# A change to a kernel

A Trainium2 kernel in raw Bass. Each change is traced through the code before it is run; then its result is given, and at the end why.

## The inputs

From the reference program:

~~~python
D_MODEL = 1024
BATCH = 1
SEQ = 256
DEPTH = 1
HEAD_DIM = 64
SCALE = HEAD_DIM ** -0.5
NEG_INF = -1e30
EPS = 1e-6
A_GROUPS = ((128, 1), (512, 4), (2048, 16))
A_HEADS_PER_GROUP = 4
A_HEADS = A_HEADS_PER_GROUP * len(A_GROUPS)
A_WIDTH = A_HEADS * HEAD_DIM
A_OUT = A_HEADS_PER_GROUP * HEAD_DIM
A_BLOCK = max(w // d for w, d in A_GROUPS)
LRU_WIDTH = D_MODEL // 2
LRU_BLOCKS = 8
LRU_BLOCK_DIM = LRU_WIDTH // LRU_BLOCKS
CONV_WIDTH = 4
LRU_C = 8.0
C_HEADS = 8
C_WIDTH = C_HEADS * HEAD_DIM
MOBA_BLOCK = 256
MOBA_TOPK = 3
MOBA_Q_CHUNK = 32
REL_BUCKETS = 32
REL_MAX_DIST = 2048
REL_HEADS = A_HEADS + C_HEADS
FFN_HIDDEN = -(-8 * D_MODEL // (3 * 256)) * 256
IN_SIZES = (A_WIDTH, A_WIDTH, A_WIDTH, LRU_WIDTH, LRU_WIDTH, C_WIDTH, C_WIDTH, C_WIDTH, 3 * D_MODEL)
IN_COLS = sum(IN_SIZES)
DEPTH_2 = 2
ROPE_THETA = 10000.0
Q_BLOCK = 128
A_HEADS_2 = 8
A_KV_HEADS = 2
A_WINDOW = 128
B_HEADS = 4
IDX_HEADS = 4
IDX_DIM = 64
IDX_TOPK_MAX = 256
C_HEADS_2 = 4
C_NOPE = 64
def setup_inputs(seed=0):
    out = dict(first_inputs(seed))
    for name, value in second_inputs(seed + 1).items():
        if name != "x":
            out[name + "_2"] = value
    return out
def setup_inputs(seed=0):
    import zlib
    import numpy as np
    out = dict(_drawn_inputs(seed))
    spreads = {}
    factors = {'lru_ba': 8.0,
     'lru_bx': 6.514,
     'attn_sinks_2': 5.63,
     'c_q_norm_g_2': 4.216,
     'c_kv_norm_g_2': 8.0}
    for name, (base, spread) in spreads.items():
        noise = np.random.default_rng([zlib.crc32(name.encode()), seed]).standard_normal(out[name].shape)
        drawn = base * np.exp(spread * noise) if base else spread * noise
        out[name] = jnp.asarray(drawn.astype(out[name].dtype))
    for name, factor in factors.items():
        out[name] = (out[name] * factor).astype(out[name].dtype)
    return out
~~~

## The kernel

This version passes the check below. Parts that the changes do not touch are left out, as marked.

~~~python
import math
from contextlib import ExitStack
import numpy as np
import concourse.bass as bass
from concourse import mybir
F32 = mybir.dt.float32
F32R = mybir.dt.float32r
ALU = mybir.AluOpType
ACT = mybir.ActivationFunctionType
AX = mybir.AxisListType
P = 128
S = 256
TT = S // P
D = 1024
# ... lines 15 to 30 left out
N_EXP, D_EXP = 16, 256
# ... lines 32 to 39 left out
TW = 2048
# ... lines 41 to 80 left out
        order.extend((kind, e, part) for part in range(parts_of(kind, e)))
# ... lines 82 to 102 left out
PAIR_ORDER = [key for key in RAW_ORDER if key[0] in "PQ"]
MOE_AT = {key: n for n, key in enumerate(MOE_ORDER)}
FIRST_LOOP = MOE_AT["B", 0, 1] + 1
RAW = 6
def moe_tile(l, kind, e, part=0):
# ... lines 108 to 112 left out
def raw_sequence():
    at, pair_at = {}, {}
    seq = []
    def add(slot, transfers, table, n):
        table[n] = len(seq)
        seq.append((slot, transfers, table is pair_at, n))
# ... lines 119 to 124 left out
        for i, (kind, e, part) in enumerate(RAW_ORDER):
            if kind in "PQ":
                add(i % RAW, 4 if kind == "P" else 2, pair_at, pair_tile(l, kind, e, part))
# ... lines 128 to 132 left out
def landed_at(i):
    return 16 * sum(transfers for slot, transfers, pair, n in RAW_SEQ[:i + 1] if slot == RAW_SEQ[i][0])
# ... lines 135 to 148 left out
OUT_BANK = (0, 6)
WARM = {0: 2, 1: 3, 9: 1, 10: 1, 11: 1, 12: 2}
def rel_bucket(dist):
    max_exact = REL_BUCKETS // 2
    d = np.maximum(dist, 0)
    df = np.maximum(d, 1).astype(np.float32)
    large = max_exact + (np.log(df / np.float32(max_exact)) / np.float32(math.log(REL_MAX / max_exact))
# ... lines 156 to 162 stand in the diff
    c = np.zeros((P, C_ALL), np.float32)
    c[:, C_ID:C_ID + P] = np.eye(P)
    delta = np.arange(P)[:, None] + P - np.arange(S)[None, :]
    c[:, C_MC:C_MC + S] = np.where(delta >= 0, 0, NEG)
    c[:, C_MA:C_MA + S] = np.where((delta >= 0) & (delta < 128), 0, NEG)
    pos = np.arange(S).astype(np.float32)
    for dim, cc, ss in ((64, C_CC, C_SS), (32, C_CC16, C_SS16)):
        inv = (1.0 / (10000.0 ** (np.arange(0, dim, 2, dtype=np.float32) / np.float32(dim)))).astype(np.float32)
        ang = pos[:, None] * inv[None, :]
# ... lines 172 to 184 stand in the diff
    for g, d in enumerate(DILATIONS):
        oh[REL_BUCKETS + g] = np.where((dist >= 0) & (dist % d == 0) & (dist <= N_BACK * d), 0, NEG)
    oh[REL_BUCKETS + 3] = np.where(dist >= 0, 0, NEG)
    ind = np.zeros((4, A_HEADS + C_HEADS), np.float32)
    for h in range(A_HEADS):
        ind[h // A_PER, h] = 1
    ind[3, A_HEADS:] = 1
    return {"shape_consts": c, "shape_buckets": oh, "shape_groups": ind}
def spread(ap, at, n):
    dims = [list(x) for x in ap.ap]
    dims.insert(at, [0, n])
    return bass.AP(ap.tensor, ap.offset, dims)
# ... lines 197 to 214 left out
def build(nc, I, out):
    with ExitStack() as ctx:
# ... lines 217 to 220 left out
        ps = ctx.enter_context(nc.psum_tensor("ps", [P, 8, 512], F32))
        def banks(a, b):
            return ps[:, a:b, :].rearrange("p a b -> p (a b)")
        raw = sb("raw", [P, 3, TW])
        whi = sb("whi", [P, 3, TW], F32R)
        wlo = sb("wlo", [P, 3, TW], F32R)
# ... lines 227 to 232 left out
        x_tok = sb("x_tok", [P, TT, D])
        cst = sb("cst", [P, C_ALL])
# ... lines 235 to 242 left out
        def carve(at, *shape):
            n = int(np.prod(shape))
            assert at + n <= arena_w
            v = arena[:, at:at + n]
            if len(shape) == 2:
                return v.rearrange("p (a b) -> p a b", a=shape[0])
            if len(shape) == 3:
                return v.rearrange("p (a b c) -> p a b c", a=shape[0], b=shape[1])
            return v
# ... lines 252 to 280 left out
        o0 = N_EXP * S
# ... lines 282 to 306 left out
        xg_hi = moe_r[:, 0:KD * SLOTS].rearrange("p (k s) -> p k s", k=KD)
        xg_lo = moe_r[:, KD * SLOTS:2 * KD * SLOTS].rearrange("p (k s) -> p k s", k=KD)
        m0 = o1 + 5376
        put = moe_r[:, m0:m0 + TT * SLOTS].rearrange("p (t s) -> p t s", t=TT)
        put_t = moe_r[:, m0 + 1280:m0 + 2048].rearrange("p (s t) -> p s t", s=3)
        hidden_pairs = carve(m0 + 768, 2, 2, P)
        xg_pairs = carve(m0 + 2048, KD, 64)
        g4_both = moe_r[:, m0 + 2560:m0 + 2576].rearrange("p (t k) -> p t k", t=TT)
# ... lines 315 to 335 stand in the diff
        inside = carve(m1 + 436, TT)
        raw_more = [carve(m1 + 440, TW), carve(2 * KD * SLOTS, TW), carve(2 * KD * SLOTS + TW, TW)]
        def raw_of(c, v=0):
            if isinstance(v, int) and raw_slot(c + 3 * v) >= 3:
                return raw_more[raw_slot(c + 3 * v) - 3]
            return raw[:, raw_slot(c + 3 * v) if isinstance(v, int) else c % 3, :]
        def raw_pair(n):
            return raw_more[pair_slot(n) - 3] if pair_slot(n) >= 3 else raw[:, pair_slot(n), :]
        xt_hi, xt_lo = (x[:, 0:8, :].rearrange("p a b -> p (a b)").rearrange("p (t d) -> p t d", t=TT) for x in (mix_hi, mix_lo))
        def by_rows(x, t):
            return x[:, t, :].rearrange("p (h j d) -> p h j d", h=2, j=4)
        def by_fours(x, t):
            return x[:, t, :].rearrange("p (h d j) -> p h j d", h=2, j=4)
# ... lines 349 to 358 left out
        def tiny(n):
# ... lines 360 to 363 left out
        st = tiny(24).rearrange("p (a b) -> p a b", a=2)
        mv = tiny(4).rearrange("p (a b) -> p a b", a=2)
        var = tiny(2)
        rstd = tiny(2)
        mhalf = tiny(4)
        negm = tiny(16).rearrange("p (a b) -> p a b", a=4)
        den = tiny(16).rearrange("p (a b) -> p a b", a=4)
        esink = tiny(16).rearrange("p (a b) -> p a b", a=4)
        rden = tiny(16).rearrange("p (a b) -> p a b", a=4)
        sinks = tiny(8)
        nsink = tiny(8)
        best = tiny(8)
        wi = tiny(8).rearrange("p (a b) -> p a b", a=2)
        cst4 = tiny(24).rearrange("p (a b) -> p a b", a=4)
        cvar = tiny(4)
        crstd = tiny(4)
        rbias = tiny(16)
        rt = [tiny(32).rearrange("p (a b) -> p a b", a=2) for _ in range(3)]
        rs = tiny(4)
# ... lines 383 to 385 left out
        bd_a = cst[:, 128:640].rearrange("p (c e) -> p c e", c=LC)
        bd_x = cst[:, 640:1152].rearrange("p (c e) -> p c e", c=LC)
# ... lines 388 to 401 left out
        tr_full, tr_hi, tr_lo = sem("tr_full"), sem("tr_hi"), sem("tr_lo")
# ... lines 403 to 433 left out
        rt_full, rt_exp, sc_turned, one_ready, counted, ord_ready, put_ready = (
            sem("rt_full"), sem("rt_exp"), sem("sc_turned"), sem("one_ready"), sem("counted"), sem("ord_ready"), sem("put_ready"))
        xt_h, xt_l, xg_full, xg_h, xg_l = sem("xt_h"), sem("xt_l"), sem("xg_full"), sem("xg_h"), sem("xg_l")
# ... lines 437 to 522 left out
        def _(sp):
            def room(i):
                pair, n = raw_user(i)
                if pair:
                    sp.wait_ge(pair_used, n + 1)
                elif n >= 0:
                    sp.wait_ge(hi_made, n + 1)
                    sp.wait_ge(lo_made, n + 1)
            def load(c, v, n, src):
                if not isinstance(v, int):
                    apart(sp, hi_made, v * 3 + (c - 2))
                    sp.wait_ge(lo_made, v * 3 + (c - 2))
# ... lines 535 to 539 left out
                sp.dma_start(d, src).then_inc(raw_in[raw_slot(c + 3 * v) if isinstance(v, int) else c % 3], 16)
            w_in = I["w_in"][0].rearrange("(k p) c -> p k c", p=P)
            for t in range(TT):
                sp.dma_start(x_tok[:, t, :], I["x"][0, t * P:(t + 1) * P, :]).then_inc(x_in[t], 16)
            for n, tile in enumerate(COL_TILES):
                load(n, 0, TW, w_in[:, :, tile * 256:(tile + 1) * 256])
            load(T_PA, 0, TW, I["p_a"][0].rearrange("(k p) c -> p k c", p=P))
            for j in range(2):
                load(T_PB + j, 0, TW, I["p_b"][0].rearrange("(k p) c -> p k c", p=P)[:, :, j * 512:(j + 1) * 512])
            for j in range(2):
                load(T_PC + j, 0, TW, I["p_c"][0].rearrange("(k p) c -> p k c", p=P)[:, :, j * 512:(j + 1) * 512])
            for j in range(4):
                load(T_WO + j, 0, TW, I["w_out"][0].rearrange("(a k p) c -> a p k c", k=2, p=P)[j])
            w_gu = I["w_gu"][0].rearrange("(k p) c -> p k c", p=P)
            w_dn = I["w_down"][0].rearrange("(a k p) c -> a p k c", k=2, p=P)
            load(T_FFN, 0, TW, w_gu[:, :, 0:256])
            load(T_FFN + 1, 0, TW, w_gu[:, :, FFN:FFN + 256])
            with sp.Fori(1, FFN_E) as e:
                load(T_FFN - 1, e, TW, w_gu[:, :, bass.ds(e * 256, 256)])
                load(T_FFN, e, TW, w_gu[:, :, bass.ds(e * 256 + FFN, 256)])
                load(T_FFN + 1, e, TW, w_dn[e - 1])
            load(T_FFN + 3 * FFN_E - 1, 0, TW, w_dn[FFN_E - 1])
# ... lines 562 to 567 left out
            def load_gate_up(n, row, k0, kk):
                room(RAW_AT[n])
                for i, w in enumerate(w_gate_up):
                    d = raw_of(n)[:, i * kk * 256:(i + 1) * kk * 256].rearrange("p (k c) -> p k c", k=kk)
                    sp.dma_start(d, w[row][:, k0 // 4, k0 % 4:k0 % 4 + kk, :]).then_inc(raw_in[raw_slot(n)], 16)
            for l in range(LAYERS):
# ... lines 574 to 578 left out
                for i, (j, c0, bank) in enumerate(L_SINGLES):
                    load(t0 + j, 0, TW, w_in2[l, :, :, c0:c0 + 256])
                    if i == 0:
                        load(t0 + J_UKV, 0, 512, I["w_ukv_2"][l])
                for j in range(4):
                    load(t0 + J_WO + j, 0, TW, w_o2[l * 4 + j])
                load(t0 + J_RT, 0, 128, w_rt)
                sp.wait_ge(o_ready, l * U_PER + (U_L0 + U_PER))
                if l == 0:
                    sp.dma_start(g_fin, rows_of(I["g_final"])).then_inc(g_in, 16)
                sp.dma_start(ln_g, rows_of(I["ln1_g_2"][l])).then_inc(gln_in, 16)
                sp.dma_start(ln_b, rows_of(I["ln1_b_2"][l])).then_inc(gln_in, 16)
                sp.wait_ge(tok_ready, l * 8 + 4)
                sp.dma_start(ln_g, rows_of(I["ln2_g_2"][l])).then_inc(gln_in, 16)
                sp.dma_start(ln_b, rows_of(I["ln2_b_2"][l])).then_inc(gln_in, 16)
                sp.wait_ge(ord_ready, l + 1)
                first = {}
# ... lines 596 to 602 stand in the diff
                    kk = 4 // parts_of(kind, e)
                    for part in range(parts_of(kind, e)):
                        load_gate_up(moe_tile(l, kind, e, part), row(e), 4 * half + kk * part, kk)
                def down(e):
                    c = D // parts_of("D", e)
                    for part in range(parts_of("D", e)):
                        load(moe_tile(l, "D", e, part), 0, 2 * c, w_d[row(e)][:, :, part * c:(part + 1) * c])
                def pair_in(x, i):
                    n = pair_tile(l, "P", x, i)
                    room(PAIR_AT[n])
                    for b in range(2):
                        for j, w in enumerate(w_gate_up):
                            d = raw_pair(n)[:, (2 * b + j) * 512:(2 * b + j + 1) * 512].rearrange("p (k c) -> p k c", k=2)
                            sp.dma_start(d, w[row(12 + 2 * x + b)][:, i // 2, i % 2 * 2:i % 2 * 2 + 2, :]).then_inc(raw_in[pair_slot(n)], 16)
                def pair_out(x, half):
                    n = pair_tile(l, "Q", x, half)
                    room(PAIR_AT[n])
                    for b in range(2):
                        d = raw_pair(n)[:, b * 1024:(b + 1) * 1024].rearrange("p (c d) -> p c d", c=2)
                        sp.dma_start(d, w_d[row(12 + 2 * x + b)][:, :, half * 512:half * 512 + 512]).then_inc(raw_in[pair_slot(n)], 16)
# ... lines 623 to 638 left out
            sp.wait_ge(tok_ready, 8 * LAYERS - 2)
            sp.dma_start(rows[:, 0, :], x_tok[:, 0, :]).then_inc(out_done, 16)
            for half in range(2):
                cols = slice(half * 512, half * 512 + 512)
                sp.wait_ge(tok_ready, 8 * LAYERS - 1 + half)
                sp.dma_start(rows[:, 1, cols], x_tok[:, 1, cols]).then_inc(out_done, 16)
            sp.wait_ge(out_done, 48)
        @block.gpsimd
        def _(pool):
# ... lines 648 to 684 left out
            pool.dma_start(cst[:, P:C_ALL], I["shape_consts"][:, P:C_ALL]).then_inc(c2_in, 16)
# ... lines 686 to 752 left out
        def _(pe):
# ... lines 754 to 822 left out
            def keep_warm(bank, n, rows=idle_rows):
                for _ in range(n):
                    pe.matmul(ps[:, bank, :].rearrange("p (a b) -> p a b", a=2), rows[:, 0, 0:P], rows, start=True, stop=True)
# ... lines 826 to 992 left out
            def experts(c0, v0, count):
                def gate_up(c, v, e):
                    first = isinstance(e, int) and e == 0
# ... lines 996 to 1014 left out
            for l in range(LAYERS):
# ... lines 1016 to 1052 left out
                else:
                    keep_warm(2, 4)
                    turn(x_tok, 0, l * 8 - 4, first_bank=2)
                    for half in range(2):
                        tile_ready(T_L + half, v)
                        for t in range(TT):
# ... lines 1059 to 1061 left out
                            x = half_columns(0, half, t, None, lambda: pe.wait_ge(tr_hi, l * 12 + 2 * t + half - 3),
                                             lambda: pe.wait_ge(tr_lo, l * 12 + 2 * t + half - 3))
# ... lines 1064 to 1160 left out
                def out_part(j, t, halves=(0, 1)):
# ... lines 1162 to 1166 left out
                    for half in halves:
                        d = slice(half * 512, half * 512 + 512)
# ... lines 1169 to 1175 left out
                def route(t, half, products):
                    n = T_L + J_RT
                    wh = whi[:, n % 3, 0:128].rearrange("p (k c) -> p k c", k=KD)
                    wl = wlo[:, n % 3, 0:128].rearrange("p (k c) -> p k c", k=KD)
                    m = slice(t * P, (t + 1) * P)
                    for k in range(4 * half, 4 * half + 4):
                        for i in products:
                            a, b = ((wh, act_hi), (wl, act_hi), (wh, act_lo))[i]
                            x = pe.matmul(ps[0:16, 4, m], a[:, k, :], b[:, k, m], start=k == 0 and i == 0, stop=k == KD - 1 and i == 2)
                    return x
                nu = l * U_PER + U_L0
                for i in range(U_PER + 3):
# ... lines 1188 to 1198 left out
                    if i in WARM:
                        keep_warm(2 if i == 1 else 3, WARM[i])
                    if 2 <= i < U_PER + 2:
                        turn_probs(unit_layer(i - 2), nu + (i - 2))
                    if i == U_PER + 2:
                        pe.wait_ge(tr_lo, l * 12 + 2)
# ... lines 1205 to 1212 left out
                turn_mix(1)
                out_part(0, 1)
                out_part(1, 1)
                pe.wait_ge(tr_lo, l * 12 + 4)
                for t in range(TT):
                    out_part(2, t)
                    out_part(3, t)
# ... lines 1220 to 1231 stand in the diff
                    pe.wait_ge(tr_lo, l * 12 + 7 + half)
                    x = route(1, half, (2,))
                x.then_inc(tile_used, 1)
                pe.wait_ge(rt_exp, l + 1)
# ... lines 1236 to 1256 stand in the diff
                    x.then_inc(xg_full, 1)
                def gather_gates():
                    pe.wait_ge(xg_l, l * KD + KD)
                    pe.wait_ge(g4_l, l + 1)
                    for q in range(3):
                        o = ps[:, KD - 1, SLOTS + q * 8:SLOTS + q * 8 + 8]
                        for t in range(TT):
                            x = pe.matmul(o, put[:, t, q * P:(q + 1) * P], g4_both[:, t, :], start=t == 0, stop=t == TT - 1)
                    x.then_inc(gsl_full, 1)
                def half_hidden(kind, p):
# ... lines 1267 to 1270 left out
                    for part in range(parts):
                        n = moe_tile(l, kind, e, part)
                        tile_ready(n)
                        wh = whi[:, n % 3, 0:TW // parts].rearrange("p (two k c) -> p two k c", two=2, k=kk)
                        wl = wlo[:, n % 3, 0:TW // parts].rearrange("p (two k c) -> p two k c", two=2, k=kk)
                        k0 = (0 if kind == "A" else 4) + part * kk
                        for i, q in enumerate((0, 1) if wide(e) else (e // 4 - 1,)):
# ... lines 1278 to 1283 left out
                            m = slice(q * P, (q + 1) * P)
# ... lines 1285 to 1303 left out
                    n = pair_tile(l, "P", x, i)
# ... lines 1305 to 1341 left out
                def down(p):
                    e = MOE_SEQ[p]
                    parts = parts_of("D", e)
                    first, last = run_begins(p), run_ends(p)
# ... lines 1346 to 1420 left out
        def _(act):
            link = Chain(act, act_seq)
            def split_hi(c, v=0, n=TW):
# ... lines 1424 to 1429 left out
                act.activation(whi[:, c % 3, 0:n], raw_of(c, v)[:, 0:n], ACT.Copy).then_inc(hi_made, 1)
            def turned_hi(n, dst, first_bank):
                for t in range(TT):
                    for half in range(2):
                        act.wait_ge(tr_full, n * 4 + (2 * t + half + 1))
                        act.activation(dst[:, 4 * half:4 * half + 4, t * P:(t + 1) * P],
                                       ps[:, first_bank + 2 * t + half, :].rearrange("p (k c) -> p k c", k=4), ACT.Copy).then_inc(tr_hi, 1)
# ... lines 1437 to 1450 left out
            def probs_out(u, n):
# ... lines 1452 to 1455 left out
                act.activation(pt[:, 0:m], banks(2, 4)[:, 0:m], ACT.Copy).then_inc(pt_ready, 1)
# ... lines 1457 to 1482 left out
            def evac(s):
# ... lines 1484 to 1514 left out
                act.activation(dst, src, ACT.Copy).then_inc(ring_free, 1)
            for s in range(N_COL):
# ... lines 1517 to 1522 left out
                if s == 4:
# ... lines 1524 to 1526 left out
                    act.activation(ext, ps[0:20, 7, :], ACT.Copy).then_inc(ext_sb, 1)
# ... lines 1528 to 1568 left out
            act.activation(mix_hi[:, 2:6, :], xc, ACT.Copy).then_inc(hb_hi, 1)
# ... lines 1570 to 1573 left out
            for j in range(2):
                act.wait_ge(m_ready, j + 1)
                act.activation(act_hi[:, 4 * j:4 * j + 4, :], merged[:, 4 * j:4 * j + 4, :], ACT.Copy).then_inc(m_hi, 1)
# ... lines 1577 to 1583 left out
            def experts(c0, v0, count):
# ... lines 1585 to 1589 left out
                def hidden(e, c, v, dst=hid_hi):
# ... lines 1591 to 1593 left out
                    act.activation(dst, f_t.rearrange("p (a b) -> p a b", a=2), ACT.Copy).then_inc(hid_h, 1)
# ... lines 1595 to 1615 left out
            for l in range(LAYERS):
# ... lines 1617 to 1629 left out
                def evac_pair(q, t):
# ... lines 1631 to 1639 left out
                    act.activation(dst, src, ACT.Copy).then_inc(ring_free, 1)
                def evac_single(i):
                    j, c0, bank = L_SINGLES[i]
                    act.wait_ge(tile_used, l * L_TILES + (T_L + j + 1))
                    act.activation(h[:, :, c0:c0 + 256], ps[:, bank, :].rearrange("p (a b) -> p a b", a=2), ACT.Copy).then_inc(ring_free, 1)
# ... lines 1645 to 1674 left out
                act.activation(mix_hi[:, 0:3, :], banks(2, 4)[:, 0:768].rearrange("p (a b) -> p a b", b=S), ACT.Copy)\
# ... lines 1676 to 1679 left out
                for t in range(TT):
                    act.activation(q_c[:, t, :], ps[:, 4 + t, 0:384], ACT.Copy).then_inc(ukv_sb, 1)
# ... lines 1682 to 1685 left out
                for t in range(TT):
                    act.activation(kv_c[:, t, :], ps[:, 6 + t, :], ACT.Copy).then_inc(ukv_sb, 1)
# ... lines 1688 to 1693 left out
                def mix_turned(half):
                    for t in range(TT):
                        act.wait_ge(tr_full, (l * 3) * 4 + (2 * half + t + 1))
                        act.activation(mix_hi[:, 4 * half:4 * half + 4, t * P:(t + 1) * P],
                                       ps[:, MIX_BANK[half][t], :].rearrange("p (k c) -> p k c", k=4), ACT.Copy).then_inc(tr_hi, 1)
# ... lines 1699 to 1714 left out
                    if i == U_PER:
                        mix_turned(0)
                mix_turned(1)
                for j in range(13, 15):
                    split(j)
                for t in range(TT):
                    for half in range(2):
# ... lines 1722 to 1730 stand in the diff
                    for part in range(parts_of(kind, e)):
                        split_hi(moe_tile(l, kind, e, part), 0, TW // parts_of(kind, e))
                def gathered(k):
                    act.wait_ge(xg_full, l * KD + k + 1)
                    act.activation(xg_pairs[:, k, :], ps[:, k, 2 * P:2 * P + 64], ACT.Copy)
                    act.activation(xg_hi[:, k, 0:2 * P], ps[:, k, 0:2 * P], ACT.Copy).then_inc(xg_h, 1)
                def silu(p):
# ... lines 1738 to 1745 left out
                def hidden(p):
                    act.wait_ge(m_turned, l * N_RUN + p + 1)
                    n = 2 if wide(MOE_SEQ[p]) else 1
                    act.activation(hs_hi[:, 0:n, :, :].rearrange("p s c q -> p (s c q)"), ps[:, 2, 0:n * 256], ACT.Copy)\
                        .then_inc(m_hi2, 1)
                def silu_pair(x):
                    act.wait_ge(pair_used, pair_tile(l, "P", x, 3) + 1)
                    act.activation(pair_silu_at, ps[:, PAIR_BANK, 0:256], ACT.Silu).then_inc(pair_silu, 1)
                def hidden_pair(x):
                    act.wait_ge(pair_turned, l * 2 + x + 1)
                    act.activation(hidden_pairs[:, x, :, :].rearrange("p c q -> p (c q)"), ps[:, 2, 0:256], ACT.Copy).then_inc(pair_hidden, 1)
                def out_rows(g):
# ... lines 1758 to 1762 left out
                    act.activation(xg_hi[:, :, g * P:(g + 1) * P], banks(b, b + 2).rearrange("p (k d) -> p k d", d=P),
                                   ACT.Copy).then_inc(y_hi, 1)
# ... lines 1765 to 1770 left out
                for n in range(FIRST_LOOP, len(MOE_ORDER) + 3):
# ... lines 1772 to 1776 left out
                    if n < len(MOE_ORDER):
                        split_hi(T_L + l * L_TILES + J_MOE + n, 0, TW // parts_of(*MOE_ORDER[n][0:2]))
# ... lines 1779 to 1796 left out
        def _(dve):
# ... lines 1798 to 1810 left out
            def turned_lo_half(n, t, half, first_bank=0):
                dve.wait_ge(tr_hi, n * 4 + (2 * t + half + 1))
                a = (slice(None), slice(4 * half, 4 * half + 4), slice(t * P, (t + 1) * P))
                dve.tensor_tensor(act_lo[a], ps[:, first_bank + 2 * t + half, :].rearrange("p (k c) -> p k c", k=4), act_hi[a].bitcast(F32),
                                  ALU.subtract).then_inc(tr_lo, 1)
            def half_of(half):
                return slice(half * 512, half * 512 + 512)
            def logits(u, n, lk):
# ... lines 1819 to 1821 left out
                p, slot = probs_at(u), u["slot"]
# ... lines 1823 to 1825 left out
                if u.get("kind") == "A":
                    j0, j1 = u["pairs"]
                    lk(ins)
                    top = negm[:, slot, 0:m].rearrange("p (b j) -> p b j", b=2)
# ... lines 1830 to 1833 left out
            def outs(u, n, lk):
                dve.wait_ge(pv_full, n + 1)
                slot = u["slot"]
# ... lines 1837 to 1867 left out
            for s in range(N_COL):
# ... lines 1869 to 1927 left out
                if s == 29:
# ... lines 1929 to 1934 left out
                    for b in range(3):
                        a = (0, 6, 8)[b]
                        dve.wait_ge(ot_hi, b + 1)
                        dve.tensor_tensor(mix_lo[:, a:a + 2, :].rearrange("p a (t q) -> p (a t) q", q=P),
                                          backward(ps[:, (2, 3, 6)[b], :].rearrange("p (a q) -> p a q", q=P)),
                                          mix_hi[:, a:a + 2, :].bitcast(F32).rearrange("p a (t q) -> p (a t) q", q=P),
                                          ALU.subtract).then_inc(ot_lo, 1)
# ... lines 1942 to 1944 left out
            dve.tensor_tensor(mix_lo[:, 2:6, :], xc, mix_hi[:, 2:6, :].bitcast(F32), ALU.subtract).then_inc(hb_lo, 1)
# ... lines 1946 to 1953 left out
            for i, (c, b0) in enumerate(((T_PB, 4), (T_PB + 1, 6), (T_PC, 0), (T_PC + 1, 2))):
# ... lines 1955 to 1964 left out
                else:
                    ins.then_inc(m_ready, 1)
                    dve.wait_ge(m_hi, half + 1)
                    dve.tensor_tensor(act_lo[:, 4 * half:4 * half + 4, :], m, act_hi[:, 4 * half:4 * half + 4, :].bitcast(F32),
                                      ALU.subtract).then_inc(m_lo, 1)
# ... lines 1970 to 2002 left out
            def experts(c0, v0, count):
# ... lines 2004 to 2021 left out
                def hidden(e, hi=hid_hi, lo=hid_lo):
                    dve.wait_ge(hid_h, e + 1)
                    dve.tensor_tensor(lo, f_t.rearrange("p (a b) -> p a b", a=2), hi.bitcast(F32), ALU.subtract).then_inc(hid_l, 1)
# ... lines 2025 to 2053 left out
            def layer(l, last):
# ... lines 2055 to 2107 left out
                dve.tensor_tensor(mix_lo[:, 0:3, :], banks(2, 4)[:, 0:768].rearrange("p (a b) -> p a b", b=S),
                                  mix_hi[:, 0:3, :].bitcast(F32), ALU.subtract).then_inc(cn_lo, 1)
# ... lines 2110 to 2119 left out
                lk(dve.tensor_scalar(mask_b[:, :], pick[:, :], SEL, 1e30, ALU.is_equal, ALU.mult))
                for o, w in ((0, S), (S, P)):
                    lk(dve.scalar_tensor_tensor(out=mask_b[:, o:o + w], in0=mask_b[:, o:o + w], scalar=NEG,
                                                in1=cst[:, C_MC + S - w:C_MC + S], op0=ALU.add, op1=ALU.add))
                split(10)
                def mix_turned(half):
                    for t in range(TT):
                        dve.wait_ge(tr_hi, (l * 3) * 4 + (2 * half + t + 1))
                        m = mix_lo[:, 4 * half:4 * half + 4, t * P:(t + 1) * P]
                        dve.tensor_tensor(m, ps[:, MIX_BANK[half][t], :].rearrange("p (k c) -> p k c", k=4),
                                          mix_hi[:, 4 * half:4 * half + 4, t * P:(t + 1) * P].bitcast(F32), ALU.subtract).then_inc(tr_lo, 1)
# ... lines 2131 to 2142 left out
                if l == 0:
                    dve.wait_ge(g_in, 16)
                    for t in range(TT):
                        lk(dve.scalar_tensor_tensor(out=x_tok[:, t, :], in0=x_tok[:, t, :], scalar=rstd[:, t:t + 1], in1=g_fin,
                                                    op0=ALU.mult, op1=ALU.mult))
                split(13)
                def layer_norm(t, parts=2, only=None):
                    for part in range(parts) if only is None else only:
                        c = slice(part * D // parts, (part + 1) * D // parts)
                        lk(dve.scalar_tensor_tensor(out=x_tok[:, t, c], in0=x_tok[:, t, c], scalar=mv[:, t, 0:1], in1=ln_g[:, c],
                                                    op0=ALU.subtract, op1=ALU.mult))
                        dve.scalar_tensor_tensor(out=x_tok[:, t, c], in0=x_tok[:, t, c], scalar=rstd[:, t:t + 1], in1=ln_b[:, c],
                                                 op0=ALU.mult, op1=ALU.add).then_inc(tok_ready, 2 // parts)
                def add_scaled(t, half, bank):
                    x = x_tok[:, t, half_of(half)]
                    return dve.scalar_tensor_tensor(out=x, in0=x, scalar=ALPHA, in1=ps[:, bank + half, :], op0=ALU.mult, op1=ALU.add)
                def add_plain(t, half, bank):
                    x = x_tok[:, t, half_of(half)]
                    return dve.tensor_tensor(x, x, ps[:, bank + half, :], ALU.add)
                for t in range(TT):
                    for half in range(2):
                        if t and half:
                            dve.wait_ge(tile_used, l * L_TILES + (T_L + J_WO + 4))
                        else:
                            dve.wait_ge(row_out, l * 3 + 2 * t + half + 1)
                        lk(add_scaled(t, half, OUT_BANK[t]))
                        stats(lk, t, half)
                    spread_of(lk, t, EPS_LN, False)
# ... lines 2171 to 2239 stand in the diff
                                                in1=spread(flat(one_g), 2, 4), op0=ALU.is_lt, op1=ALU.mult))
                    lk(dve.tensor_tensor(gates_t, gates_t, sc, ALU.mult))
                    lk(dve.tensor_reduce(rs[:, 0:2], gates_t, AX.X, ALU.add))
                    lk(dve.reciprocal(rs[:, 0:2], rs[:, 0:2]))
                    lk(dve.tensor_tensor(gates_t, gates_t, spread(rs[:, 0:2], 2, N_EXP), ALU.mult))
                    lk(dve.tensor_reduce(g4, gates_t.rearrange("p t (g k) -> p t k g", k=4), AX.X, ALU.add))
                    dve.tensor_copy(g4_hi, g4).then_inc(g4_h, 1)
                    dve.wait_ge(g4_h, l + 1)
                    dve.tensor_tensor(g4_lo, g4, g4_hi.bitcast(F32), ALU.subtract).then_inc(g4_l, 1)
                    lk(dve.tensor_tensor(gsl[:, 0:TT, :], g4, spread(inside, 2, 4), ALU.mult))
                def split(kind, e, parts=(0, 1)):
                    for part in parts:
                        split_lo(moe_tile(l, kind, e, part), 0, TW // parts_of(kind, e))
                def gathered(k):
                    dve.wait_ge(xg_h, l * KD + k + 1)
                    dve.tensor_tensor(xg_lo[:, k, 0:2 * P], ps[:, k, 0:2 * P], xg_hi[:, k, 0:2 * P].bitcast(F32), ALU.subtract).then_inc(xg_l, 1)
# ... lines 2256 to 2263 left out
                def hidden(p):
# ... lines 2265 to 2267 left out
                    dve.tensor_tensor(w(hs_lo), ps[:, 2, 0:n * 256], w(hs_hi).bitcast(F32), ALU.subtract).then_inc(m_lo2, 1)
# ... lines 2269 to 2272 left out
                def out_rows(g):
                    b = DOWN_BANKS[GROUP_BANK[g]]
                    m = slice(g * P, (g + 1) * P)
                    dve.wait_ge(y_hi, l * 3 + Y_PLACE[g])
                    dve.tensor_tensor(xg_lo[:, :, m], banks(b, b + 2).rearrange("p (k d) -> p k d", d=P),
                                      xg_hi[:, :, m].bitcast(F32), ALU.subtract).then_inc(y_lo, 1)
# ... lines 2279 to 2287 left out
                def gathered_gates():
                    dve.wait_ge(gsl_full, l + 1)
                    dve.tensor_reduce(gsl[:, 2:5, :], ps[:, KD - 1, SLOTS:SLOTS + 24].rearrange("p (q two k) -> p q k two", q=3, two=2),
                                      AX.X, ALU.add).then_inc(gsl_sb, 1)
# ... lines 2292 to 2373 left out
~~~

## The check

Each version is built for the chip and then run in the instruction-level simulator with its race detector on. The run must end, and the outputs must be finite and agree with the reference within bounds. A version can fail by a data race, a semaphore race, a deadlock, NaN or inf, wrong values, a read of memory that it has not written, or a refusal by the build. The simulator fills memory that was never written with NaN and refuses most reads of bytes that still belong to an earlier tile.

## Change 1, to the kernel above

~~~diff
--- before.py
+++ after.py
@@ -156,7 +156,7 @@
                          * np.float32(REL_BUCKETS - max_exact)).astype(np.int32)
     return np.where(d < max_exact, d, np.minimum(large, REL_BUCKETS - 1))
 C_ID, C_MC, C_MA, C_CC, C_SS, C_CC16, C_SS16, C_TRI, C_G8 = 0, 128, 384, 640, 768, 896, 960, 1024, 1040
-C_SGN, C_ONE, C_UP, C_SLOT = 1048, 1152, 1280, 1408
+C_FOUR, C_UP, C_SLOT = 1152, 1280, 1408
 SLOTS = 3 * P
 C_ALL = C_SLOT + SLOTS
 def shape_constants():
@@ -172,13 +172,12 @@
         co, si = np.cos(ang), np.sin(ang)
         c[:, cc:cc + 2 * dim] = np.concatenate([co, co], 1).reshape(TT, P, dim).transpose(1, 0, 2).reshape(P, -1)
         c[:, ss:ss + 2 * dim] = np.concatenate([-si, si], 1).reshape(TT, P, dim).transpose(1, 0, 2).reshape(P, -1)
-    c[:, C_TRI:C_TRI + 16] = (np.arange(4)[None, :] < np.arange(4)[:, None]).astype(np.float32).reshape(-1)
-    c[:, C_G8:C_G8 + 8] = np.tile(np.arange(4), 2)
-    c[:, C_SGN:C_SGN + 8] = np.repeat([-1, 1], 4)
-    c[:, C_ONE:C_ONE + P] = 1
-    c[:, C_UP:C_UP + P] = np.arange(P)[:, None] < np.arange(P)[None, :]
+    c[:, C_TRI:C_TRI + 16] = np.where(np.arange(4)[None, :] < np.arange(4)[:, None], -np.finfo(np.float32).tiny, 0).reshape(-1)
+    c[:, C_G8:C_G8 + 8] = np.concatenate([np.arange(4), np.full(4, -4096)]) / (4 * P)
+    c[:, C_FOUR:C_FOUR + P] = 4
+    c[:, C_UP:C_UP + P] = 4 * (np.arange(P)[:, None] < np.arange(P)[None, :])
     slot = np.arange(SLOTS)
-    c[:, C_SLOT:C_SLOT + SLOTS] = S + np.where(slot < 2 * P + 64, slot, slot - 64)
+    c[:, C_SLOT:C_SLOT + SLOTS] = 4 * (S * (1 + slot // P) + np.where(slot < 2 * P + 64, slot % P, slot % P - 64))
     dist = S - 1 - np.arange(2 * S)
     oh = np.zeros((REL_BUCKETS + 4, 2 * S), np.float32)
     oh[:REL_BUCKETS] = (rel_bucket(dist)[None] == np.arange(REL_BUCKETS)[:, None]) & (dist >= 0)[None]
@@ -315,21 +314,19 @@
         g4_hi, g4_lo = g4_both[:, :, 0:4], g4_both[:, :, 4:8]
         m1 = m0 + 2576
         gt8 = carve(m1, 128)
-        eq8 = carve(m1 + 128, 128)
         cnt8 = carve(m1 + 256, 32)
-        sel_b = carve(m1 + 288, TT, N_EXP)
+        pair_sums = carve(m1 + 288, 8, 4)
+        more_sums = carve(m1 + 440 + TW + 38, 8, 2)
         gsum = carve(m1 + 320, 8)
-        cntg = carve(m1 + 328, 8)
         one_g = carve(m1 + 336, TT, 4)
         gates_t = carve(m1 + 344, TT, N_EXP)
         g4 = carve(m1 + 376, TT, 4)
-        key = carve(m1 + 440 + TW, 8)
+        key_sb = carve(m1 + 440 + TW, 8)
         sorted_key = carve(m1 + 440 + TW + 8, 8)
         above = carve(m1 + 440 + TW + 16, 4, 4)
         rank = carve(m1 + 440 + TW + 32, 4)
         gsl_pair = carve(m1 + 440 + TW + 36, 2)
-        vec8 = carve(m1 + 392, 8).bitcast(mybir.dt.int32)
-        at_g = carve(m1 + 400, 4)
+        vec8 = carve(m1 + 392, 8).bitcast(mybir.dt.uint32)
         place = carve(m1 + 404, TT, 4)
         pos = carve(m1 + 412, TT)
         gsl = carve(m1 + 416, 5, 4)
@@ -596,7 +593,7 @@
                 def row(e):
                     g = e // 4
                     if g not in first:
-                        first[g] = sp.value_load(vec8[0:1, 2 * g:2 * g + 1], min_val=0, max_val=3)
+                        first[g] = sp.value_load(vec8[0:1, g:g + 1], min_val=0, max_val=3)
                     return first[g] * 4 + (l * N_EXP + e % 4)
                 def gate_up(e, half):
                     kind = "AB"[half]
@@ -1220,12 +1217,12 @@
                 turn(x_tok, 0, l * 8, True)
                 keep_warm(5, 6)
                 tile_ready(T_L + J_RT, v)
-                for half in range(2):
-                    pe.wait_ge(tr_lo, l * 12 + 5 + half)
-                    route(0, half, (0, 1, 2))
+                pe.wait_ge(tr_lo, l * 12 + 5)
+                route(0, 0, (0, 1, 2))
                 keep_warm(5, 4)
                 turn(x_tok, 1, l * 8, True)
-                keep_warm(5, 2)
+                pe.wait_ge(tr_lo, l * 12 + 6)
+                route(0, 1, (0, 1, 2))
                 for half in range(2):
                     pe.wait_ge(tr_hi, l * 12 + 7 + half)
                     route(1, half, (0, 1))
@@ -1236,21 +1233,23 @@
                 for t in range(TT):
                     x = pe.transpose(ps[:, 5, t * 16:(t + 1) * 16], gt_sb[:, t * P:(t + 1) * P], ident[0:16, 0:16])
                 x.then_inc(sc_turned, 1)
-                keep_warm(7, 12)
+                fours, upper = cst[:, C_FOUR:C_FOUR + P], cst[:, C_UP:C_UP + P]
+                group_key = ps[:, 3, 0:8].rearrange("p (a g) -> p a g", a=2)
+                keep_warm(7, 6)
+                pe.matmul(group_key, fours, cst[:, C_G8:C_G8 + 8].rearrange("p (a g) -> p a g", a=2), start=True, stop=False)
                 pe.wait_ge(one_ready, l + 1)
-                ones, upper = cst[:, C_ONE:C_ONE + P], cst[:, C_UP:C_UP + P]
-                pe.matmul(ps[:, 5, 32:36], ones, one_g[:, 0, :], start=True, stop=False)
-                pe.matmul(ps[:, 5, 32:36], ones, one_g[:, 1, :], start=False, stop=True).then_inc(counted, 1)
+                pe.matmul(group_key, fours, spread(one_g[:, 0, :], 1, 2), start=False, stop=False)
+                pe.matmul(group_key, fours, spread(one_g[:, 1, :], 1, 2), start=False, stop=True).then_inc(counted, 1)
                 pe.matmul(ps[:, 6, 0:8], upper, one_g.rearrange("p t g -> p (t g)"), start=True, stop=False)
-                pe.matmul(ps[:, 6, 4:8], ones, one_g[:, 0, :], start=False, stop=True).then_inc(counted, 1)
+                pe.matmul(ps[:, 6, 4:8], fours, one_g[:, 0, :], start=False, stop=True).then_inc(counted, 1)
                 xk_hi, xk_lo = (x.rearrange("p t (k d) -> p t k d", k=KD) for x in (xt_hi, xt_lo))
-                keep_warm(7, 10)
+                keep_warm(7, 6)
                 pe.wait_ge(put_ready, l + 1)
-                pe.wait_ge(xt_l, l * 3 + 2)
+                pe.wait_ge(xt_l, l * 4 + 2)
                 n = 2 * P + 64
                 for k in range(KD):
                     if k == KD // 2:
-                        pe.wait_ge(xt_l, l * 3 + 3)
+                        pe.wait_ge(xt_l, l * 4 + 4)
                     for t in range(TT):
                         pe.matmul(ps[:, k, 0:n], xk_hi[:, t, k, :], put[:, t, 0:n], start=t == 0, stop=False)
                         x = pe.matmul(ps[:, k, 0:n], xk_lo[:, t, k, :], put[:, t, 0:n], start=False, stop=t == TT - 1)
@@ -1722,9 +1721,11 @@
                         act.wait_ge(tr_full, (l * 3 + 1) * 4 + (2 * t + half + 1))
                         act.activation(act_hi[:, 4 * half:4 * half + 4, t * P:(t + 1) * P],
                                        ps[:, 2 * t + half, :].rearrange("p (k c) -> p k c", k=4), ACT.Copy).then_inc(tr_hi, 1)
-                    act.activation(by_rows(xt_hi, t), by_fours(x_tok, t), ACT.Copy).then_inc(xt_h, 1)
+                    if t == 0:
+                        act.activation(by_rows(xt_hi, t), by_fours(x_tok, t), ACT.Copy).then_inc(xt_h, 1)
                 act.wait_ge(tile_used, l * L_TILES + (T_L + J_RT + 1))
                 act.activation(gt_sb, ps[0:16, 4, 0:S], ACT.Exp, scale=-1.0).then_inc(rt_exp, 1)
+                act.activation(by_rows(xt_hi, 1), by_fours(x_tok, 1), ACT.Copy).then_inc(xt_h, 1)
                 act.wait_ge(rt_exp, l + 1)
                 act.activation(rt[2][0:16, 0, 0:1], gt_sb[:, 0:1], ACT.Silu)
                 def split(kind, e):
@@ -2171,69 +2172,61 @@
                     if t == 0:
                         split(14)
                     else:
-                        for part in range(2):
-                            turned_lo_half(l * 3 + 1, 0, part)
+                        turned_lo_half(l * 3 + 1, 0, 0)
                     dve.wait_ge(gln_in, l * 64 + 32)
                     dve.wait_ge(rstd_ready, l * 4 + 7 + t)
                     layer_norm(t, 1 + t)
+                turned_lo_half(l * 3 + 1, 0, 1)
                 for half in range(2):
                     turned_lo_half(l * 3 + 1, 1, half)
                 def rest_of(t, halves):
                     dve.wait_ge(xt_h, l * 2 + t + 1)
                     dve.tensor_tensor(by_rows(xt_lo, t)[:, halves, :, :], by_fours(x_tok, t)[:, halves, :, :],
                                       by_rows(xt_hi, t)[:, halves, :, :].bitcast(F32), ALU.subtract).then_inc(xt_l, 1)
-                rest_of(0, slice(0, 2))
+                rest_of(0, slice(0, 1))
                 dve.wait_ge(sc_turned, l + 1)
                 sc, bi, _ = rt
                 lk(dve.tensor_scalar(sc, ps[:, 5, 0:32].rearrange("p (t e) -> p t e", t=TT), 1.0, None, ALU.add))
                 lk(dve.reciprocal(sc, sc))
                 lk(dve.tensor_tensor(bi, sc, spread(rbias, 1, TT), ALU.add))
                 tri = cst[:, C_TRI:C_TRI + 16].rearrange("p (j k) -> p j k", k=4)
-                def beaten(val, n):
-                    gt = gt8[:, 0:16 * n].rearrange("p (g j k) -> p g j k", j=4, k=4)
-                    eq = eq8[:, 0:16 * n].rearrange("p (g j k) -> p g j k", j=4, k=4)
+                def beaten(val, n, test):
+                    less = gt8[:, 0:16 * n].rearrange("p (g j k) -> p g j k", j=4, k=4)
                     v3 = val.rearrange("p (g k) -> p g k", k=4)
-                    vk, vj = spread(v3, 2, 4), spread(v3, 3, 4)
-                    dve.tensor_tensor(gt, vk, vj, ALU.is_gt)
-                    lk(dve.tensor_tensor(eq, vk, vj, ALU.is_equal))
-                    lk(dve.tensor_tensor(eq, eq, spread(tri, 1, n), ALU.mult))
-                    lk(dve.tensor_tensor(gt, gt, eq, ALU.add))
-                def ranks(n, r):
-                    lk(dve.tensor_reduce(r, gt8[:, 0:16 * n].rearrange("p (a k) -> p a k", k=4), AX.X, ALU.add))
+                    lk(dve.tensor_tensor(less, spread(v3, 2, 4), spread(v3, 3, 4), ALU.subtract))
+                    lk(dve.tensor_tensor(less, less, spread(tri, 1, n), test))
+                def over(n, r, how):
+                    return dve.tensor_reduce(r, gt8[:, 0:16 * n].rearrange("p (a k) -> p a k", k=4), AX.X, how)
                 flat = lambda x: x.rearrange("p t e -> p (t e)")
-                b4 = flat(bi).rearrange("p (g a b) -> p g a b", a=2, b=2)
-                top, both = (x.rearrange("p (g a) -> p g a", a=2) for x in (flat(sel_b)[:, 0:16], flat(sel_b)[:, 16:32]))
-                dve.tensor_tensor(top, b4[:, :, :, 0], b4[:, :, :, 1], ALU.max)
-                lk(dve.tensor_tensor(both, b4[:, :, :, 0], b4[:, :, :, 1], ALU.add))
-                dve.tensor_tensor(gsum, top[:, :, 0], top[:, :, 1], ALU.add)
-                lk(dve.tensor_tensor(cntg, both[:, :, 0], both[:, :, 1], ALU.max))
-                lk(dve.tensor_tensor(gsum, gsum, cntg, ALU.max))
-                beaten(gsum, 2)
-                ranks(2, cntg)
-                dve.tensor_scalar(flat(one_g), cntg, 0.5, None, ALU.is_lt).then_inc(one_ready, 1)
+                b4 = flat(bi).rearrange("p (g k) -> p g k", k=4)
+                dve.tensor_tensor(pair_sums[:, :, 0:3], b4[:, :, 0:3], b4[:, :, 1:4], ALU.add)
+                dve.tensor_tensor(pair_sums[:, :, 3:4], b4[:, :, 0:1], b4[:, :, 3:4], ALU.add)
+                lk(dve.tensor_tensor(more_sums, b4[:, :, 0:2], b4[:, :, 2:4], ALU.add))
+                lk(dve.tensor_tensor(pair_sums[:, :, 0:2], pair_sums[:, :, 0:2], more_sums, ALU.max))
+                lk(dve.tensor_reduce(gsum, pair_sums, AX.X, ALU.max))
+                beaten(gsum, 2, ALU.is_le)
+                over(2, flat(one_g), ALU.min).then_inc(one_ready, 1)
                 rest_of(1, slice(0, 1))
                 dve.wait_ge(counted, l * 2 + 1)
-                lk(dve.scalar_tensor_tensor(out=key.rearrange("p (a b) -> p a b", a=2), in0=spread(ps[:, 5, 32:36], 1, 2), scalar=4.0,
-                                            in1=cst[:, C_G8:C_G8 + 8].rearrange("p (a b) -> p a b", a=2), op0=ALU.mult, op1=ALU.add))
-                lk(dve.max(sorted_key, key))
-                lk(dve.tensor_copy(vec8, sorted_key))
-                dve.tensor_scalar(vec8, vec8, 3, None, ALU.bitwise_and).then_inc(ord_ready, 1)
-                dve.wait_ge(ord_ready, l + 1)
-                lk(dve.tensor_tensor(above, spread(key[:, 0:4], 1, 4), spread(key[:, 0:4], 2, 4), ALU.is_gt))
+                keys = ps[:, 3, 0:8]
+                dve.tensor_copy(key_sb, keys)
+                lk(dve.max(sorted_key, keys))
+                dve.max_index(vec8, sorted_key, key_sb).then_inc(ord_ready, 1)
+                lk(dve.tensor_tensor(above, spread(key_sb[:, 0:4], 1, 4), spread(key_sb[:, 0:4], 2, 4), ALU.is_gt))
                 lk(dve.tensor_reduce(rank, above, AX.X, ALU.add))
-                lk(dve.scalar_tensor_tensor(out=at_g, in0=rank, scalar=1.0, in1=rank, op0=ALU.min, op1=ALU.add))
                 dve.wait_ge(counted, l * 2 + 2)
-                lk(dve.scalar_tensor_tensor(out=place, in0=spread(at_g, 1, TT), scalar=float(P),
+                lk(dve.scalar_tensor_tensor(out=place, in0=spread(rank, 1, TT), scalar=4.0 * S,
                                             in1=ps[:, 6, 0:8].rearrange("p (t g) -> p t g", t=TT), op0=ALU.mult, op1=ALU.add))
                 lk(dve.tensor_tensor(place, place, one_g, ALU.mult))
                 lk(dve.tensor_reduce(pos, place, AX.X, ALU.add))
                 for t in range(TT):
                     ins = dve.tensor_scalar(put[:, t, :], cst[:, C_SLOT:C_SLOT + SLOTS], pos[:, t:t + 1], None, ALU.is_equal)
                 ins.then_inc(put_ready, 1)
-                rest_of(1, slice(1, 2))
-                dve.tensor_scalar(inside, pos, float(S), None, ALU.is_lt)
-                beaten(flat(bi), 8)
-                ranks(8, cnt8)
+                for t in range(TT):
+                    rest_of(t, slice(1, 2))
+                dve.tensor_scalar(inside, pos, 4.0 * S, None, ALU.is_lt)
+                beaten(flat(bi), 8, ALU.is_gt)
+                lk(over(8, cnt8, ALU.add))
                 def gates():
                     g3 = flat(gates_t).rearrange("p (g k) -> p g k", k=4)
                     lk(dve.scalar_tensor_tensor(out=g3, in0=cnt8.rearrange("p (g k) -> p g k", k=4), scalar=1.5,
~~~

### Trace

1. Hunks in order.
 - Constants: `C_SGN`, `C_ONE` go and `C_FOUR` = 1152 comes; `C_TRI`, `C_G8`, `C_UP`, `C_SLOT` get new values.
 - Arena carves: `eq8`, `sel_b`, `cntg`, `key`, `at_g` go; `pair_sums`, `more_sums`, `key_sb` come; `vec8` becomes uint32.
 - SP: `row` loads `vec8[0:1, g:g+1]`.
 - PE: `route(0, 1, ...)` moves behind `turn(x_tok, 1, ...)`; the group count moves from bank 5 to bank 3 with a constant term; the `xt_l` waits become `l * 4 + 2` and `l * 4 + 4`.
 - ACT: the `xt_hi` copy for t=1 moves behind the Exp.
 - DVE: `turned_lo_half(0, 1)` moves, `rest_of` splits into four, and the top-two sums, `beaten`, keys and `place` are rewritten.

2. Arena carves. `pair_sums` is 32 wide at m1+288..320, the old `sel_b` bytes; `gsum` begins at 320. `key_sb` takes the old `key` bytes. `more_sums` is 8×2 = 16 wide at m1+440+TW+38..54, right after `gsl_pair` (+36..38) and after `raw_more[0]`, which ends at m1+440+TW. It overlaps no printed carve at that end. `carve` asserts against `arena_w`, whose line is left out, so the total cannot be formed here.

3. Does moving `turned_lo_half` break the `tr_lo` counts or make a cycle? With n = l*3+1 the base is l*12+4. DVE order is now (0,0) → 5, LN of t=1, (0,1) → 6, (1,0) → 7, (1,1) → 8. PE waits 5, runs `route(0, 0)`, turns t=1, then waits 6, 7, 8. The turn needs LN of t=1, which on DVE follows only (0,0); (0,0) needs `tr_hi` from ACT's t=0 pass, which needs only the turn of t=0. There is no cycle. Bank 1, which (0,1) reads late, is not rewritten meanwhile: t=1 goes to banks 2 and 3, by ACT's `ps[:, 2 * t + half, :]`, and warm-up goes to bank 5.

4. Bank 4 accumulation. `route(0, 0)` starts with `start=k == 0 and i == 0`, and `route(0, 1)` must finish before `route(1, 0, ...)` starts another group in that bank, because the Trainium skill's PSUM page says a first matmul clears the bits of the whole bank. The new order has `route(0, 1)` before the t=1 loop, so columns 0:128 are complete by then.

5. Bank 3 for `group_key`. The previous users are the t=1 half-1 transpose, ACT's copy out and DVE's subtraction. PE has waited `tr_lo` l*12+8 in `route(1, 1, (2,))` before it reaches the new matmul, and that increment follows DVE's read, which followed ACT's. The three matmuls into bank 3 have only a wait on `one_ready` between them; warm-up goes to bank 7 beforehand. The start flag appears once. DVE reads bank 3 after `counted` l*2+1; PE's next bank-3 write is the gather, behind `put_ready`, which follows `lk(dve.max(sorted_key, keys))`. That bank is ordered both ways.

6. Are the constant's bytes present when the first matmul runs without `one_ready`? They are `cst` 1040:1048 and 1152:1280, loaded by the Pool DMA with `c2_in`. DVE's `mask_b` computation already uses `C_MC` from that DMA, and PE later waits on DVE's `tr_lo`. The explicit `c2_in` wait is in left-out lines. `bd_x` ends at 1152, so `C_FOUR` does not lie under it.

7. Key values. 4·128·g/512 = g, and 4·128·(-8) = -4096, both exact. Adding 4·one_g over both t gives 4·count+g in columns 0..3 and -4096+4·count in 4..7. Counts total 256, so 4·count ≤ 1024 and the last four stay negative. The first four are distinct, so `dve.max` puts them first and `max_index` returns their positions 0..3. The old key stood twice in eight places, hence index 2g; now index g is right, within 0..3. Ties exist only among the last four, which `row` never loads.

8. Ordering of `key_sb`. `dve.tensor_copy(key_sb, keys)` carries no `lk`, and `max_index` reads it. Between them stands `lk(dve.max(...))`. `Chain` is left out, but the before code wrote `gt` unlinked, then a linked `eq`, then read `gt`; the DVE queue is strict FIFO, so a linked later instruction covers the earlier one. `pair_sums` uses the same shape: two unlinked writes, linked `more_sums`, then the read. `max_index` gives its increment to `ord_ready`, which SP waits on. DVE's own wait is gone, but no later printed DVE line reads `vec8`.

9. `beaten`. less[j,k] = v_k - v_j. `tri` is -tiny for k<j, else 0. With `is_le`: for k<j a difference 0 fails and a negative one passes; for k≥j 0 passes. The minimum over k is 1 only for the first maximum, the old one-hot. With `is_gt`: k<j counts ties, k≥j counts strict excess, so the sum equals the old rank. Non-tied score differences are far above tiny. `gt8` 0:32 reduces to 8 and 0:128 to 32, fitting `one_g` and `cnt8`.

10. Top-two sum. The pairs are (0,1),(1,2),(2,3),(0,3) in `pair_sums`, and (0,2),(1,3) in `more_sums`, all six. The maximum pair sum is the top-two sum, from the same single additions as before, so ties behave alike.

11. `place`. Bank 6 holds 4·(prior tokens in the group), with t=1 adding 4·(t=0 total). pos = 4·(256·rank + idx). Slots 0..127 hold 4·(256+i), rank 1; 128..255 hold 4·(512+i), rank 2; 256..319 hold 4·(768+i), rank 3; 320..383 repeat rank 3. Rank 1 has at most 128 tokens, rank 2 at most 85, rank 3 at most 64. `inside` is pos < 1024, i.e. rank 0, whose largest pos is 1020. This is the old placement.

12. `xt_l`. Per layer: (0,h0) 1, (1,h0) 2, `put_ready`, (0,h1) 3, (1,h1) 4. PE waits 2 for k 0..3 and 4 from k=4. `by_rows` has h outermost, so h0 is columns 0:512, k 0..3 of 128 each. DVE's late h1 writes touch 512:1024, disjoint from PE's reads. A layer adds 4 and the waits step by l*4. For l=1 the waits are 6 and 8, which match.

13. ACT move. The t=1 copy waits behind `tile_used`, from PE's last route, which needs `tr_lo` 8; DVE gives that before `rest_of(1, ...)`. DVE reaches `sc_turned` first and it depends only on the Exp. `xt_h` l*2+2 therefore arrives. PE's reads of `xt_hi` are covered because DVE waited `xt_h` before each `xt_l`.

14. Legality. `dve.max` reads one PSUM input of eight values; `max_index` reads SBUF and writes uint32. `place` has one PSUM input. The matmul operands are fp32 in SBUF, with a repeated step-0 dim on the moving side only. No engine is given a memory it cannot reach.

15. Weighing. No fault was found in counts, banks, values or order. The riskiest new access is `max_index` on `key_sb`, closed by `lk(dve.max(sorted_key, keys))` between. Remaining doubt lies in the unseen `arena_w` and in possible unseen users of dropped names. The forecast is a pass.

Verdict before the run: it passes the check (chance of passing: 85 in 100).

### Result

The version passed the check. It also gave the right result on a Trainium2 chip.

## Why change 1 passed

A near version failed with a data race:

~~~text
PsumBankConflict: PSUM bank conflict (core 0): DVE READ(ps) and the earlier PE WRITE(ps) both use PSUM bank 6, partitions 0-31, and nothing orders them: the earlier instruction is PE instruction #3716 and engine DVE is only synchronized with PE instructions through #3714.
Prior Instruction I-4844 :  PE Matmult out=[dt.float32@ps_set+3076:[[4096, 128], [1, 4]]] in=[dt.float32@arena_set+15456:[[17936, 128], [1, 4]], dt.float32@cst_set+1152:[[1792, 128], [1, 128]]] start_tensor_calc=False stop_tensor_calc=True tile_size=(128, 128) tile_position=(0, 0)  update:S[counted]++1
[cut]
~~~

From that version to this one:

~~~diff
--- before.py
+++ after.py
@@ -1235,5 +1235,5 @@
                 x.then_inc(sc_turned, 1)
                 fours, upper = cst[:, C_FOUR:C_FOUR + P], cst[:, C_UP:C_UP + P]
-                group_key = ps[:, 6, 8:16].rearrange("p (a g) -> p a g", a=2)
+                group_key = ps[:, 3, 0:8].rearrange("p (a g) -> p a g", a=2)
                 keep_warm(7, 6)
                 pe.matmul(group_key, fours, cst[:, C_G8:C_G8 + 8].rearrange("p (a g) -> p a g", a=2), start=True, stop=False)
@@ -2209,5 +2209,5 @@
                 rest_of(1, slice(0, 1))
                 dve.wait_ge(counted, l * 2 + 1)
-                keys = ps[:, 6, 8:16]
+                keys = ps[:, 3, 0:8]
                 dve.tensor_copy(key_sb, keys)
                 lk(dve.max(sorted_key, keys))
~~~

The place most easily broken is DVE's read of the group keys, released by the first `counted` increment while PE still writes the per-token places.

PE issues three matmuls into `group_key`, the last with `.then_inc(counted, 1)`. Two more then go to `ps[:, 6, 0:8]` and `ps[:, 6, 4:8]`, the second incrementing `counted` again. DVE waits only `counted, l * 2 + 1` before it reads `keys`.

Here `keys = ps[:, 3, 0:8]`, so that early read touches bank 3 alone. PE does not write bank 3 again until the gather, behind `put_ready`, which DVE gives later. Bank 6 is read only after `dve.wait_ge(counted, l * 2 + 2)`.

The near version put the keys at `ps[:, 6, 8:16]`. Its message names a PE write at `ps_set+3076`, which is 6·512+4, the matmul into `ps[:, 6, 4:8]` (#3716). DVE was synchronized only through #3714, likely the last `group_key` matmul. The DVE read is not printed, but `keys` is the likely one.

The columns are disjoint; the bank is not. The rule is in the message and in the Trainium skill's PSUM page: order two engines by bank and quadrant, not by address.

The trace in hindsight. The forecast was right. Step 5 decided it: `counted` l*2+1 before the read, and PE's next bank-3 write behind `put_ready`. It did not set that read against the bank-6 matmuls still running, and step 11 did not quote the `counted, l * 2 + 2` wait that guards `place`; both close in the printed code.



Step 8's "a linked later instruction covers the earlier one" rested on the left-out `Chain`, supported by FIFO issue and the earlier code, not by a completion rule. Step 2 left `arena_w` open and step 6 the `c2_in` wait. The pass settles the space check, and the simulator found no fault at either of the other two. The chip run gave the right result separately.

To carry over. When a PSUM result gets its own earlier semaphore value, check that no matmul issued after that increment writes the same bank and quadrant before the reader is done, even in other columns.
